# A change to a kernel

A Trainium2 kernel in Tile for eight cores. Each change is traced through the code before it is run; then its result is given, and at the end why.

## The inputs

From the reference program:

~~~python
D_MODEL = 1024
BATCH = 1
SEQ = 1024
DEPTH = 1
CHUNK = 64
Q_BLOCK = 128
ATT_WIDTH = D_MODEL // 2
N_DIFF_HEADS = 4
DIFF_HEAD_DIM = ATT_WIDTH // (2 * N_DIFF_HEADS)
GMLP_WIDTH = D_MODEL - ATT_WIDTH
N_GMLP_GROUPS = 4
GMLP_GROUP_DIM = GMLP_WIDTH // N_GMLP_GROUPS
GMLP_CHUNK = 128
IN_WIDTH = 3 * ATT_WIDTH + 2 * GMLP_WIDTH
D_FF = 2816
CONV_WIDTH = 3
ROPE_THETA = 10000.0
LN_EPS = 1e-5
DEEPNORM_ALPHA = (2 * DEPTH) ** 0.25
DEEPNORM_BETA = (8 * DEPTH) ** -0.25
kernel_name = "hybrid_diffattn_gmlp_convffn_deepnorm"
_first_inputs = setup_float32
_narrow_inputs = setup_float32
~~~

The reference program's inputs, by name, type and shape, before any split over the cores:

~~~text
x: bfloat16 [1, 1024, 1024]
w_in: bfloat16 [1, 1024, 2560]
lambda_q1: bfloat16 [1, 64]
lambda_k1: bfloat16 [1, 64]
lambda_q2: bfloat16 [1, 64]
lambda_k2: bfloat16 [1, 64]
subln_g: bfloat16 [1, 128]
gmlp_ln_g: bfloat16 [1, 512]
gmlp_ln_b: bfloat16 [1, 512]
w_spatial: bfloat16 [1, 4, 128, 128]
b_spatial: bfloat16 [1, 4, 128]
w_out: bfloat16 [1, 1024, 1024]
ln1_g: bfloat16 [1, 1024]
ln1_b: bfloat16 [1, 1024]
w_gate: bfloat16 [1, 1024, 2816]
w_up: bfloat16 [1, 1024, 2816]
conv_w: bfloat16 [1, 3, 2816]
conv_b: bfloat16 [1, 2816]
w_down: bfloat16 [1, 2816, 1024]
ln2_g: bfloat16 [1, 1024]
ln2_b: bfloat16 [1, 1024]
~~~

## The kernel

This version passes the check below.

~~~python
import math
import numpy as np
import ml_dtypes
import concourse.bass as bass
from concourse import mybir
from concourse.replica_groups import get_cc_xor_peer_info
F32 = mybir.dt.float32
BF = mybir.dt.bfloat16
ACT = mybir.ActivationFunctionType
ALU = mybir.AluOpType
AX = mybir.AxisListType
ALPHA = 2.0 ** 0.25
LAMBDA_INIT = 0.8 - 0.6 * math.exp(-0.3 * 0)
EPS = 1e-5
ALL8 = ("core_a", "core_b", "hbm")
GROUPS = [list(range(8))]
NEG = -1e30
def input_shard_spec():
    return {
        "x": (None, ALL8, None),
        "w_gate": (None, None, ALL8),
        "w_up": (None, None, ALL8),
        "conv_w": (None, None, ALL8),
        "conv_b": (None, ALL8),
    }
def _bf(a):
    return np.ascontiguousarray(np.asarray(a, dtype=np.float32).astype(ml_dtypes.bfloat16))
def _tables():
    pos = np.arange(1024, dtype=np.float64)
    inv = 1.0 / (10000.0 ** (np.arange(0, 64, 2, dtype=np.float64) / 64))
    ang = pos[None, :] * inv[:, None]
    cos = np.cos(ang)
    sin = np.sin(ang)
    trig = np.stack([cos, sin], axis=1)
    ident = np.eye(128)
    rot = np.zeros((64, 64))
    for j in range(32):
        rot[j + 32, j] = -1.0
        rot[j, j + 32] = 1.0
    sc = np.ones((1, 128))
    sc[0, :64] = 0.125
    big_r = np.zeros((128, 128))
    big_r[:64, :64] = rot
    big_r[64:, 64:] = rot
    tri = np.triu(np.ones((128, 128)))
    mats = np.stack([ident * sc, big_r * sc, tri], axis=1)
    hi = _bf(ALPHA * ident)
    lo = _bf(ALPHA * ident - hi.astype(np.float64))
    pair = np.ascontiguousarray(np.tile(np.eye(32), (4, 4)).astype(np.float32))
    return _bf(trig), _bf(ident), _bf(mats), pair, np.ascontiguousarray(np.stack([hi, lo], axis=1))
def kernel(tc, ins, outs):
    nc = tc.nc
    out = outs[0]
    trig_np, id_np, mats_np, pair_np, al_np = _tables()
    pair_d = nc.inline_tensor(pair_np, name="pair_const")
    al_d = nc.inline_tensor(al_np, name="al_const")
    trig_d = nc.inline_tensor(trig_np, name="trig_const")
    id_d = nc.inline_tensor(id_np, name="id_const")
    mats_d = nc.inline_tensor(mats_np, name="mats_const")
    E = mybir.EngineType
    x = ins["x"][0]
    w_in = ins["w_in"][0]
    pid = nc.sync.partition_id()
    head = pid // 2
    def after(later, earlier, sync=True):
        tc.add_manual_dep(later.ins, earlier.ins.name, mybir.DependencyInfo(
            mybir.DependencyClass.Sync if sync else mybir.DependencyClass.NoSync, mybir.DependencyReason.DATA), reason="order")
    with tc.sbuf_pool(name="sb", bufs=1) as pool, tc.sbuf_pool(name="wk", bufs=2) as work, \
            tc.psum_pool(name="pa", bufs=2) as pa, tc.psum_pool(name="pb", bufs=4) as pb, \
            tc.manual_schedule(engines={E.PE, E.Activation, E.DVE, E.SP, E.Pool}):
        def bank(name, dt=F32, shape=None):
            return pb.tile(shape or [128, 512], dt, name=name, tag="B")
        def wide(name):
            return pa.tile([128, 1024], F32, name=name, tag="A")
        NP, KP, NB = 4, 2, 4
        ident = pool.tile([128, 128], BF, name="ident")
        nc.scalar.dma_start(out=ident[:], in_=id_d[:, :])
        mats = pool.tile([128, 3, 128], BF, name="mats")
        nc.scalar.dma_start(out=mats[:], in_=mats_d[:, :, :])
        nc.scalar.preload_act_table_set("natural_log_exp_and_others")
        x_own = pool.tile([128, 1024], BF, name="x_own")
        nc.sync.dma_start(out=x_own[:], in_=x[:, :])
        w_qk = pool.tile([128, 8, 128], BF, name="w_qk")
        w_v = pool.tile([128, 8, 128], BF, name="w_v")
        trig = pool.tile([128, 2, 1024], BF, name="trig")
        nc.sync.dma_start(out=w_qk[:, :, 0:64], in_=w_in[:, bass.ds(pid * 64, 64)].rearrange("(k p) c -> p k c", p=128))
        nc.sync.dma_start(out=w_qk[:, :, 64:128], in_=w_in[:, bass.ds(pid * 64 + 512, 64)].rearrange("(k p) c -> p k c", p=128))
        nc.sync.dma_start(out=trig[0:32], in_=trig_d[:, :, :])
        nc.sync.dma_start(out=w_v[:], in_=w_in[:, bass.ds(head * 128 + 1024, 128)].rearrange("(k p) c -> p k c", p=128))
        vec = pool.tile([29, 128], BF, name="vec")
        nc.vector.memset(vec[:], 0.0)
        CB = 16
        nc.sync.dma_start(out=vec[0:8, :], in_=ins["ln1_g"][0].rearrange("(k p) -> k p", p=128))
        nc.sync.dma_start(out=vec[8:16, :], in_=ins["ln1_b"][0].rearrange("(k p) -> k p", p=128))
        for ft, n in ((0, 128), (1, 128), (2, 96)):
            nc.sync.dma_start(out=vec[CB + 3 * ft:CB + 3 + 3 * ft, 0:n], in_=ins["conv_w"][0, :, ft * 128:ft * 128 + n])
        nc.sync.dma_start(out=vec[CB + 9:CB + 11, :], in_=ins["conv_b"][0, 0:256].rearrange("(t f) -> t f", f=128))
        nc.sync.dma_start(out=vec[CB + 11:CB + 12, 0:96], in_=ins["conv_b"][0:1, 256:352])
        nc.sync.dma_start(out=vec[28:29, :], in_=ins["subln_g"][0:1, :])
        w_zb = [pool.tile([128, 8, 512], BF, name=f"w_zb{h}", tag=f"w_zb{h}") for h in range(2)]
        al_id = pool.tile([128, 2, 128], BF, name="al_id")
        w_sp = pool.tile([128, 4, 128], BF, name="w_sp")
        bs_row = pool.tile([1, 512], BF, name="bs_row")
        lg_bc = pool.tile([128, 512], BF, name="lg_bc")
        lb_bc = pool.tile([128, 512], BF, name="lb_bc")
        gated = []
        def load_zb(h):
            return nc.sync.dma_start(out=w_zb[h][:],
                                     in_=w_in[:, 1536 + h * 512:2048 + h * 512].rearrange("(k p) c -> p k c", p=128))
        gated.append(load_zb(1))
        nc.sync.dma_start(out=w_sp[:], in_=ins["w_spatial"][0].rearrange("g t s -> t g s"))
        nc.sync.dma_start(out=bs_row[:], in_=ins["b_spatial"].rearrange("o g t -> o (g t)"))
        load_zb(0)
        nc.sync.dma_start(out=al_id[:], in_=al_d[:, :, :])
        nc.sync.dma_start(out=lg_bc[:], in_=ins["gmlp_ln_g"][0:1, :].broadcast_to([128, 512]))
        nc.sync.dma_start(out=lb_bc[:], in_=ins["gmlp_ln_b"][0:1, :].broadcast_to([128, 512]))
        w_o = pool.tile([128, 8, 1024], BF, name="w_o")
        for h in (1, 0):
            nc.sync.dma_start(out=w_o[:, 4 * h:4 * h + 4, :],
                              in_=ins["w_out"][0, 512 * h:512 * h + 512, :].rearrange("(k p) c -> p k c", p=128))
        w_g = pool.tile([128, 8, 352], BF, name="w_g")
        w_u = pool.tile([128, 8, 352], BF, name="w_u")
        zero = pool.tile([128, 512], BF, name="zero")
        nc.vector.memset(zero[:], 0.0)
        neghalf = pool.tile([128, 4], F32, name="neghalf")
        nc.vector.memset(neghalf[:], -0.5)
        negm = pool.tile([128, 8, 128], BF, name="negm")
        nc.vector.memset(negm[:], 0.0)
        v_aug = pool.tile([128, 8, 129], BF, name="v_aug")
        nc.vector.memset(v_aug[:, :, 128:129], 1.0)
        eps = pool.tile([128, 1], F32, name="eps")
        nc.vector.memset(eps[:], EPS)
        qmask = pool.tile([128, 4], F32, name="qmask")
        nc.gpsimd.memset(qmask[:], 0.0)
        for e in range(4):
            nc.gpsimd.memset(qmask[32 * e:32 * e + 32, e:e + 1], 1.0)
        ones = pool.tile([128, 128], BF, name="ones")
        nc.vector.memset(ones[:], 1.0)
        qk_aug = pool.tile([128, 2, 1024], BF, name="qk_aug")
        qv = qk_aug[96:97, 0, :].rearrange("p (b c) -> p b c", c=128)
        kv = qk_aug[96:97, 1, :].rearrange("p (b c) -> p b c", c=128)
        o_send = pool.tile([128, 8, 128], BF, name="o_send")
        o_recv = pool.tile([128, 8, 128], BF, name="o_recv")
        x1T_send = pool.tile([128, 8, 128], BF, name="x1T_send")
        KORD = (0, 1, 4, 5, 2, 3, 6, 7)
        h_send = [pool.tile([128, 1024], BF, name=f"h_send{i}") for i in range(3)]
        h_recv = [pool.tile([128, 8, 128], BF, name=f"h_recv{i}") for i in range(3)]
        y_send = [pool.tile([128, 256], BF, name=f"y_send{b}") for b in range(NB)]
        xT = pool.tile([128, NP, 8, KP, 128], BF, name="xT", tag="xT")
        lamv = pool.tile([128, 4, 64], BF, name="lamv")
        xoT = pool.tile([128, 8, 128], BF, name="xoT")
        pT = pool.tile([128, 8, 1024], BF, name="pT", tag="pT")
        with tc.collective(replica_groups=GROUPS, sems=NP + 1, shared_outs=[xT[:], o_recv[:]]) as cc:
            def warm(n):
                wm = wide("warm")
                for i in range(n):
                    nc.tensor.matmul(wm[:, 0:512], zero[:, 0:128], zero[:], start=True, stop=True)
            warm(4)
            for i in range(NP):
                tp = bank("tp", BF, [128, KP, 128])
                for n in range(KP):
                    k = i * KP + n
                    nc.tensor.transpose(tp[:, n, :], x_own[:, k * 128:k * 128 + 128], ident[:])
                dst = xoT[:, i * KP:i * KP + KP, :]
                if i % 2 == 0:
                    nc.vector.tensor_copy(dst, tp[:])
                else:
                    nc.scalar.copy(dst, tp[:])
                inc = cc.remote_dma_broadcast_einops(xT[:, i], dst, remote_sem=cc.sems[i], repeat="R p k f -> S p R k f")
                cc.wait_inc(cc.sems[i], inc, acquire=[xT[:, i]])
            warm(11)
            nc.vector.tensor_copy(trig[32:64], trig[0:32])
            nc.vector.tensor_copy(trig[64:128], trig[0:64])
            nc.gpsimd.memset(qk_aug[64:97, :, :], 0.0)
            nc.gpsimd.memset(qk_aug[64:65, 1, :], 1.0)
            nc.gpsimd.memset(qv[:, :, 0:64], NEG)
            nc.gpsimd.memset(kv[:, :, 64:128], 1.0)
            for i, n in enumerate(["lambda_q1", "lambda_k1", "lambda_q2", "lambda_k2"]):
                nc.gpsimd.dma_start(out=lamv[:, i, :], in_=ins[n][0:1, :].broadcast_to([128, 64]))
            nc.gpsimd.memset(h_send[2][96:128, :], 0.0)
            def turn(h, qk_ps):
                cs = slice(h * 512, h * 512 + 512)
                qk_sb = work.tile([128, 512], BF, name="qk_sb")
                nc.scalar.copy(qk_sb[:], qk_ps[:])
                qa = work.tile([128, 512], BF, name="qa")
                qb = work.tile([128, 512], BF, name="qb")
                nc.vector.tensor_tensor(qa[:], qk_sb[:], trig[:, 0, cs], ALU.mult)
                nc.vector.tensor_tensor(qb[:], qk_sb[:], trig[:, 1, cs], ALU.mult)
                return qa, qb
            v_todo = [(p, rb, n) for p in range(NP) for rb in range(8) for n in range(KP)]
            def v_proj(count):
                for _ in range(min(count, len(v_todo))):
                    p, rb, n = v_todo.pop(0)
                    o = rb % 4 * 128
                    nc.tensor.matmul(v_ps[rb // 4][:, o:o + 128], xT[:, p, rb, n, :], w_v[:, p * KP + n, :],
                                     start=False, stop=(p == NP - 1 and n == KP - 1 and rb % 4 == 3))
            def v_copy(h):
                nc.scalar.copy(v_aug[:, 4 * h:4 * h + 4, 0:128], v_ps[h][:].rearrange("p (b c) -> p b c", b=4))
            def scores(i, s_ps, o):
                qs = slice(i * 128, i * 128 + 128)
                for c0 in range(0, i * 128, 512):
                    c1 = min(c0 + 512, i * 128)
                    nc.tensor.matmul(s_ps[:, o + c0:o + c1], qk_aug[0:65, 0, qs], qk_aug[0:65, 1, c0:c1], start=True, stop=True)
                nc.tensor.matmul(s_ps[:, o + i * 128:o + i * 128 + 128], qk_aug[0:97, 0, qs], qk_aug[0:97, 1, qs], start=True, stop=True)
            def row_max(i, s_ps, o):
                nc.vector.tensor_reduce(negm[:, i, 64:65], s_ps[:, o:o + i * 128 + 128], AX.X, ALU.max, negate=True)
            def put_max(i0, i1):
                m_ps = bank("m_ps")
                for i in range(i0, i1):
                    nc.tensor.matmul(m_ps[:, (i - i0) * 128:(i - i0) * 128 + 128], negm[:, i, :], ident[:], start=True, stop=True)
                put = nc.vector.tensor_copy if i0 == 6 else nc.scalar.copy
                put(qk_aug[64:65, 0, i0 * 128:i1 * 128], m_ps[64:65, 0:(i1 - i0) * 128])
            def s_mm(js, i0, i1):
                st = bank("st_ps")
                o = 0
                for j in js:
                    ks = slice(j * 128, j * 128 + 128)
                    q0 = max(j, i0) * 128
                    if j >= i0:
                        nc.tensor.matmul(st[:, o:o + 128], qk_aug[0:97, 1, ks], qk_aug[0:97, 0, ks], start=True, stop=True)
                        o += 128
                        q0 += 128
                    w = i1 * 128 - q0
                    if w:
                        nc.tensor.matmul(st[:, o:o + w], qk_aug[0:65, 1, ks], qk_aug[0:65, 0, q0:i1 * 128], start=True, stop=True)
                        o += w
                return st
            def s_exp(js, i0, i1, st):
                if js[-1] <= i0 and len(js) > 1:
                    w = (i1 - i0) * 128
                    nc.scalar.activation(pT[:, js[0]:js[-1] + 1, i0 * 128:i1 * 128],
                                         st[:, 0:len(js) * w].rearrange("p (j q) -> p j q", q=w), ACT.Exp)
                    return
                o = 0
                for j in js:
                    q0 = max(j, i0) * 128
                    w = i1 * 128 - q0
                    nc.scalar.activation(pT[:, j, q0:i1 * 128], st[:, o:o + w], ACT.Exp)
                    o += w
            def probs(js, i0, i1):
                s_exp(js, i0, i1, s_mm(js, i0, i1))
            rec = pool.tile([128, 8], F32, name="rec")
            def attend_mm(o_ps, i, js):
                for j in js:
                    nc.tensor.matmul(o_ps[:, i % 2, 0:129], pT[:, j, i * 128:i * 128 + 128], v_aug[:, j, :],
                                     start=(j == 0), stop=(j == i))
            def attend(i0):
                o_ps = (o_w[:, i0 * 128:i0 * 128 + 512] if i0 % 4 == 0 else bank("o_b")[:]).rearrange("p (n c) -> p n c", n=2)
                for i in (i0, i0 + 1):
                    attend_mm(o_ps, i, range(i + 1))
                attend_out(o_ps, i0)
            def attend_out(o_ps, i0):
                nc.vector.reciprocal(rec[:, i0:i0 + 2], o_ps[:, :, 128])
                nc.vector.tensor_tensor(o_send[:, i0:i0 + 2, :], o_ps[:, :, 0:128],
                                        rec[:, i0:i0 + 2].unsqueeze(2).broadcast_to([128, 2, 128]), ALU.mult)
            lp = pool.tile([128, 2, 64], F32, name="lp")
            ls = pool.tile([128, 2], F32, name="ls")
            le = pool.tile([128, 2], F32, name="le")
            nlam = pool.tile([128, 1], F32, name="nlam")
            qk_ps = [bank("qk0"), bank("qk1")]
            v_ps = [bank("v0"), bank("v1")]
            for h in range(2):
                nc.tensor.matmul(v_ps[h][:], zero[:, 0:128], zero[:], start=True, stop=False)
            for p in range(NP):
                for h in range(2):
                    for n in range(KP):
                        k = p * KP + n
                        m = nc.tensor.matmul(qk_ps[h][:], w_qk[:, k, :], xT[:, p, 4 * h:4 * h + 4, n, :], start=(k == 0), stop=(k == 7))
                        if p == 0 and h == 0 and n == 0:
                            after(gated[0], m)
                if p < NP - 1:
                    v_proj(7)
            ab = [turn(0, qk_ps[0]), turn(1, qk_ps[1])]
            v_proj(13)
            rp0 = [bank("rpq"), bank("rpk")]
            for n in range(2):
                for t in range(2):
                    nc.tensor.matmul(rp0[t][64 * t:64 * t + 64, :], mats[:, n, 64 * t:64 * t + 64], ab[0][n][:],
                                     start=(n == 0), stop=(n == 1), tile_position=(0, 64 * t))
            v_proj(4)
            rp1 = wide("rp1")[:, 0:512]
            for n in range(2):
                nc.tensor.matmul(rp1, mats[:, n, :], ab[1][n][:], start=(n == 0), stop=(n == 1))
            nc.scalar.copy(qk_aug[0:64, 0, 0:512], rp0[0][0:64, :])
            nc.vector.tensor_copy(qk_aug[0:64, 1, 0:512], rp0[1][64:128, :])
            for t in range(2):
                nc.scalar.copy(qk_aug[0:64, t, 512:1024], rp1[64 * t:64 * t + 64, :])
            s01, s2, s3 = wide("s01"), bank("s2"), bank("s3")
            scores(0, s01, 0)
            scores(1, s01, 512)
            scores(2, s2, 0)
            scores(3, s3, 0)
            row_max(0, s01, 0)
            row_max(1, s01, 512)
            row_max(2, s2, 0)
            row_max(3, s3, 0)
            def score_max(i):
                sw = wide("s_w")
                scores(i, sw, 0)
                row_max(i, sw, 0)
            v_proj(8)
            score_max(4)
            v_proj(8)
            score_max(5)
            v_proj(64)
            v_copy(0)
            put_max(0, 4)
            v_copy(1)
            zg = bank("zg")
            def g_mm(k0, k1):
                for k in range(k0, k1):
                    nc.tensor.matmul(zg[:], xoT[:, k, :], w_zb[1][:, k, :], start=(k == 0), stop=(k == 7))
            score_max(6)
            probs([0], 0, 4)
            probs([1, 3], 0, 4)
            put_max(4, 6)
            score_max(7)
            g_mm(0, 2)
            probs([2], 0, 4)
            probs([0, 1], 4, 6)
            probs([2, 3], 4, 6)
            g_mm(2, 4)
            put_max(6, 8)
            nc.vector.tensor_tensor(lp[:], lamv[:, 0::2, :], lamv[:, 1::2, :], ALU.mult)
            nc.vector.tensor_reduce(ls[:], lp[:], AX.X, ALU.add)
            probs([4, 5], 4, 6)
            g_mm(4, 5)
            probs([0, 1], 6, 8)
            o_w = wide("o_w")
            attend(0)
            probs([2, 3], 6, 8)
            probs([4, 5], 6, 8)
            attend(2)
            probs([6, 7], 6, 8)
            nc.scalar.activation(le[:], ls[:], ACT.Exp)
            attend(4)
            nc.vector.tensor_tensor(nlam[:], le[:, 1:2], le[:, 0:1], ALU.subtract)
            nc.vector.tensor_scalar(nlam[:], nlam[:], -LAMBDA_INIT, None, ALU.add)
            o_x = wide("o_x")[:].rearrange("p (n c) -> p n c", n=2)
            attend_mm(o_x, 6, range(4))
            attend_mm(o_x, 7, range(4))
            attend_mm(o_x, 6, range(4, 7))
            attend_mm(o_x, 7, range(4, 8))
            attend_out(o_x, 6)
            zu = wide("zu")
            def u_mm(g):
                for k in range(8):
                    nc.tensor.matmul(zu[:, g * 128:g * 128 + 128], w_zb[0][:, k, g * 128:g * 128 + 128], xoT[:, k, :],
                                     start=(k == 0), stop=(k == 7))
            inc = cc.remote_dma_broadcast_einops(o_recv[:], o_send[:], remote_sem=cc.sems[NP], rearrange="R p S f -> S p R f")
            o_trig = cc.last_trigger
            cc.wait_inc(cc.sems[NP], inc, acquire=[o_recv[:]])
            g_mm(5, 8)
            wsT = pool.tile([128, 4, 128], BF, name="wsT")
            tpw = bank("tpw", BF, [128, 4, 128])
            for g in range(4):
                nc.tensor.transpose(tpw[:, g, :], w_sp[:, g, :], ident[:])
            vec_ps = bank("vec_ps", BF, [128, 64])
            nc.tensor.transpose(vec_ps[:, 0:29], vec[:], ident[0:29, 0:29])
            nc.vector.tensor_tensor(wsT[:], tpw[:], mats[:, 2, :].unsqueeze(1).broadcast_to([128, 4, 128]), ALU.mult)
            cols = pool.tile([128, 29], F32, name="cols")
            nc.vector.tensor_copy(cols[:], vec_ps[:, 0:29])
            sub_g = pool.tile([128, 1], F32, name="sub_g")
            nc.vector.tensor_scalar(sub_g[:], cols[:, 28:29], 1.0 - LAMBDA_INIT, None, ALU.mult)
            nc.scalar.preload_act_table_set("gelu_and_others")
            for g in range(4):
                u_mm(g)
            vg = pool.tile([128, 512], BF, name="vg")
            nc.scalar.activation(vg[:], zg[:], ACT.Gelu)
            uT = pool.tile([128, 512], BF, name="uT")
            nc.scalar.activation(uT[:], zu[:, 0:512], ACT.Gelu)
            nc.scalar.preload_act_table_set("natural_log_exp_and_others")
        d = nc.sync.dma_start(out=w_g[:], in_=ins["w_gate"][0].rearrange("(k p) c -> p k c", p=128))
        after(d, o_trig)
        nc.sync.dma_start(out=w_u[:], in_=ins["w_up"][0].rearrange("(k p) c -> p k c", p=128))
        bc = {}
        for n in ("ln1_g", "ln1_b"):
            bc[n] = pool.tile([128, 1024], BF, name=n + "_bc")
            nc.sync.dma_start(out=bc[n][:], in_=ins[n][0:1, :].broadcast_to([128, 1024]))
        for n in ("ln2_g", "ln2_b"):
            bc[n] = pool.tile([128, 256], BF, name=n + "_bc")
            for e in range(4):
                nc.sync.dma_start(out=bc[n][32 * e:32 * e + 32, :], in_=ins[n][0:1, 256 * e:256 * e + 256].broadcast_to([32, 256]))
        pair = pool.tile([128, 128], F32, name="pair")
        nc.sync.dma_start(out=pair[:], in_=pair_d[:, :])
        x1T = pool.tile([128, NP, 8, KP, 128], BF, name="x1T", tag="xT")
        w_d2 = pool.tile([96, 8, 1024], BF, name="w_d2", tag="pT")
        w_d = pool.tile([128, 8, 2, 1024], BF, name="w_d")
        wd_src = ins["w_down"][0].rearrange("(r f) d -> r f d", r=8)
        def load_d(r):
            return nc.sync.dma_start(out=w_d[:, r, :, :], in_=wd_src[r, 0:256, :].rearrange("(t p) d -> p t d", p=128))
        for r in range(2):
            load_d(r)
        with tc.collective(replica_groups=GROUPS, sems=NP + 3, shared_outs=[x1T[:], *[t[:] for t in h_recv]]) as cc:
            sems = list(cc.sems)
            catT = pool.tile([128, 8, 128], BF, name="catT")
            sg6 = pool.tile([128, 4, 6], F32, name="sg6")
            mv = pool.tile([128, 4, 2], F32, name="mv")
            rs = pool.tile([128, 4], F32, name="rs")
            for g in range(4):
                nc.vector.bn_stats(sg6[:, g, :], vg[:, g * 128:g * 128 + 128])
            for g in range(4):
                nc.vector.bn_aggr(mv[:, g, :], sg6[:, g, :])
            nc.gpsimd.tensor_scalar(rs[:], mv[:, :, 1], EPS, None, ALU.add)
            nc.gpsimd.tensor_tensor(rs[:], rs[:], neghalf[:], ALU.pow)
            mixs = [bank("mix0"), bank("mix1")]
            for h in range(2):
                for n in range(2):
                    nc.tensor.matmul(mixs[h][:], al_id[:, n, :], x_own[:, h * 512:h * 512 + 512], start=(n == 0), stop=False)
            def mix_mm(h, k, last=False):
                nc.tensor.matmul(mixs[h][:], catT[:, k, :], w_o[:, k, h * 512:h * 512 + 512], start=False, stop=last)
            gate = wide("gate")[:, 0:512]
            nc.tensor.matmul(gate, ones[0:1, :], bs_row[:], start=True, stop=False)
            vn = pool.tile([128, 4, 128], BF, name="vn")
            od = pool.tile([128, 4, 128], F32, name="od")
            sq = pool.tile([128, 4, 128], BF, name="sq")
            ss = pool.tile([128, 4], F32, name="ss")
            for e in range(2):
                nc.vector.scalar_tensor_tensor(od[:, 2 * e:2 * e + 2, :], o_recv[:, 4 * e + 1:4 * e + 4:2, :], nlam[:],
                                               o_recv[:, 4 * e:4 * e + 3:2, :], ALU.mult, ALU.add)
            for g in range(4):
                nc.vector.scalar_tensor_tensor(sq[:, g, :], od[:, g, :], 1.0, od[:, g, :], ALU.mult, ALU.mult, accum_out=ss[:, g:g + 1])
            nc.scalar.activation(ss[:], ss[:], ACT.Ln, bias=eps[:], scale=1.0 / 128)
            nc.scalar.activation(ss[:], ss[:], ACT.Exp, scale=-0.5)
            for g in range(4):
                nc.vector.tensor_scalar(vn[:, g, :], vg[:, g * 128:g * 128 + 128], mv[:, g, 0:1], rs[:, g:g + 1],
                                        ALU.subtract, ALU.mult)
            vnf = vn[:].rearrange("p g d -> p (g d)")
            nc.vector.tensor_tensor(vnf, vnf, lg_bc[:], ALU.mult)
            nc.vector.tensor_tensor(vnf, vnf, lb_bc[:], ALU.add)
            odn = pool.tile([128, 4, 128], BF, name="odn")
            for g in range(4):
                if g == 3:
                    nc.vector.tensor_scalar(odn[:, g, :], od[:, g, :], ss[:, g:g + 1], None, ALU.mult)
                else:
                    nc.scalar.activation(odn[:, g, :], od[:, g, :], ACT.Copy, scale=ss[:, g:g + 1])
            warm(5)
            for g in range(4):
                nc.tensor.matmul(gate[:, g * 128:g * 128 + 128], vn[:, g, :], wsT[:, g, :], start=False, stop=(g == 3))
            warm(1)
            for e in range(2):
                nc.vector.tensor_tensor(catT[:, 4 + 2 * e:6 + 2 * e, :].rearrange("p g t -> p (g t)"), gate[:, 256 * e:256 * e + 256],
                                        uT[:, 256 * e:256 * e + 256], ALU.mult)
            tpa = [bank("tpa0", BF, [128, 2, 128]), bank("tpa1", BF, [128, 2, 128])]
            for g in (0, 1, 2, 3):
                nc.tensor.transpose(tpa[g // 2][:, g % 2, :], odn[:, g, :], ident[:])
            nc.scalar.activation(catT[:, 0:2, :], tpa[0][:], ACT.Copy, scale=sub_g[:])
            nc.scalar.activation(catT[:, 2:4, :], tpa[1][:], ACT.Copy, scale=sub_g[:])
            for k in range(4, 8):
                for h in range(2):
                    mix_mm(h, k)
            for h in range(2):
                for k in range(4):
                    mix_mm(h, k, k == 3)
            warm(6)
            def stats(acc, name):
                s6 = pool.tile([128, 2, 6], F32, name=name + "_s6")
                m2 = pool.tile([128, 2], F32, name=name + "_m2")
                for h in range(2):
                    nc.vector.bn_stats(s6[:, h, :], acc[h][:])
                nc.vector.bn_aggr(m2[:], s6[:])
                rst = pool.tile([128, 1], F32, name=name + "_rst")
                nc.scalar.activation(rst[:], m2[:, 1:2], ACT.Ln, bias=eps[:])
                nc.scalar.activation(rst[:], rst[:], ACT.Exp, scale=-0.5)
                return m2, rst
            m1, rst1 = stats(mixs, "l1")
            nb = pool.tile([128, 1], F32, name="nb")
            nc.vector.scalar_tensor_tensor(nb[:], m1[:, 0:1], -1.0, rst1[:], ALU.mult, ALU.mult)
            xn = pool.tile([128, 1024], BF, name="xn")
            for e in range(2):
                es = slice(e * 256, e * 256 + 256)
                fs = slice(512 + e * 256, 768 + e * 256)
                nc.vector.tensor_scalar(xn[:, es], mixs[0][:, es], m1[:, 0:1], rst1[:], ALU.subtract, ALU.mult)
                nc.scalar.activation(xn[:, fs], mixs[1][:, es], ACT.Identity, bias=nb[:], scale=rst1[:])
            tpx = []
            for i in range(NP):
                tpx.append(bank("tpx", BF, [128, KP, 128]))
                for n in range(KP):
                    k = KORD[i * KP + n]
                    nc.tensor.transpose(tpx[i][:, n, :], xn[:, k * 128:k * 128 + 128], ident[:])
            warm(8)
            for i in range(NP):
                for n in range(KP):
                    q = i * KP + n
                    k = KORD[q]
                    if i % 2 == 0:
                        nc.vector.tensor_scalar(x1T_send[:, q, :], tpx[i][:, n, :], cols[:, k:k + 1], cols[:, 8 + k:9 + k], ALU.mult, ALU.add)
                    else:
                        nc.scalar.activation(x1T_send[:, q, :], tpx[i][:, n, :], ACT.Identity, bias=cols[:, 8 + k:9 + k], scale=cols[:, k:k + 1])
            nc.scalar.preload_act_table_set("silu_and_others")
            for i in range(NP):
                inc = cc.remote_dma_broadcast_einops(x1T[:, i], x1T_send[:, i * KP:i * KP + KP, :], remote_sem=sems[i],
                                                     repeat="R p k f -> S p R k f")
                cc.wait_inc(sems[i], inc, acquire=[x1T[:, i]])
            x_trig = cc.last_trigger
            for r in range(2, 8):
                d = load_d(r)
                if r == 2:
                    after(d, x_trig)
            nc.sync.dma_start(out=w_d2[:], in_=wd_src[:, 256:352, :].rearrange("r p d -> p r d"))
            t1 = pool.tile([128, 1024], F32, name="t1", tag="t1")
            ax1 = pool.tile([128, 1024], BF, name="ax1")
            nc.vector.tensor_tensor(t1[:], xn[:], bc["ln1_g"][:], ALU.mult)
            nc.vector.tensor_tensor(t1[:], t1[:], bc["ln1_b"][:], ALU.add)
            nc.vector.tensor_scalar(ax1[:], t1[:], ALPHA, None, ALU.mult)
            y_buf = [pool.tile([128, 2, 8, 256], BF, name=f"y_buf{b}", tag=f"w_zb{b}") for b in range(2)]
            y_all = [y_buf[b // 2][:, b % 2] for b in range(NB)]
            for b in range(2):
                nc.gpsimd.memset(y_buf[b][:], 0.0)
            def rhs_of(q, h):
                return x1T[:, q // KP, 4 * h:4 * h + 4, q % KP, :]
            def send_h(ft):
                inc = cc.remote_dma_broadcast_einops(h_recv[ft][:], h_send[ft][:].rearrange("p (s f) -> p s f", s=8),
                                                     remote_sem=sems[NP + ft], rearrange="R p S f -> S p R f")
                cc.wait_inc(sems[NP + ft], inc, acquire=[h_recv[ft][:]])
            def conv(ft, n, gp):
                cb = CB + 3 * ft
                yc = work.tile([128, 1024], F32, name="yc")
                nc.scalar.activation(yc[0:n, :], gp[0:n, :], ACT.Identity, bias=cols[0:n, CB + 9 + ft:CB + 10 + ft], scale=cols[0:n, cb + 2:cb + 3])
                nc.vector.scalar_tensor_tensor(yc[0:n, 1:1024], gp[0:n, 0:1023], cols[0:n, cb + 1:cb + 2], yc[0:n, 1:1024], ALU.mult, ALU.add)
                nc.vector.scalar_tensor_tensor(yc[0:n, 2:1024], gp[0:n, 0:1022], cols[0:n, cb:cb + 1], yc[0:n, 2:1024], ALU.mult, ALU.add)
                return yc
            def full_tile(ft):
                fs = slice(ft * 128, ft * 128 + 128)
                gp = wide("gp")
                ups = [bank("up0"), bank("up1")]
                def mm(w, dst, q, h):
                    nc.tensor.matmul(dst, w[:, KORD[q], fs], rhs_of(q, h), start=(q == 0), stop=(q == 7))
                step = KP if ft == 0 else 8
                for q0 in range(0, 8, step):
                    for h in range(2):
                        for q in range(q0, q0 + step):
                            mm(w_g, gp[:, h * 512:h * 512 + 512], q, h)
                    if ft == 0:
                        for h in range(2):
                            for q in range(q0, q0 + step):
                                mm(w_u, ups[h][:], q, h)
                if ft != 0:
                    for h in range(2):
                        for q in range(8):
                            mm(w_u, ups[h][:], q, h)
                yc = conv(ft, 128, gp)
                sg = work.tile([128, 1024], BF, name="sg")
                nc.scalar.activation(sg[:], yc[:], ACT.Silu)
                for h in range(2):
                    hs = slice(h * 512, h * 512 + 512)
                    nc.vector.tensor_tensor(h_send[ft][:, hs], ups[h][:], sg[:, hs], ALU.mult)
                send_h(ft)
            def packed_tile():
                gp = wide("gp")
                uc = bank("uc")
                for h in range(2):
                    hs = slice(h * 512, h * 512 + 512)
                    for q in range(8):
                        for e in range(4):
                            w, f0 = (w_g, 256 + 32 * e) if e < 3 else (w_u, 320)
                            nc.tensor.matmul(gp[32 * e:32 * e + 32, hs], w[:, KORD[q], f0:f0 + 32], rhs_of(q, h),
                                             start=(q == 0), stop=(q == 7), tile_position=(0, 32 * e))
                for q in range(8):
                    for h in range(2):
                        nc.tensor.matmul(uc[64 * h:64 * h + 64, :], w_u[:, KORD[q], 256:320], rhs_of(q, h),
                                         start=(q == 0), stop=(q == 7), tile_position=(0, 64 * h))
                yc = conv(2, 96, gp)
                sg = work.tile([128, 1024], BF, name="sg")
                sh = pool.tile([128, 512], BF, name="sh")
                nc.scalar.activation(sg[0:64, 0:512], yc[0:64, 0:512], ACT.Silu)
                nc.scalar.activation(sh[64:128, :], yc[0:64, 512:1024], ACT.Silu)
                nc.scalar.activation(sg[96:128, :], yc[64:96, :], ACT.Silu)
                nc.vector.tensor_tensor(h_send[2][0:64, 0:512], uc[0:64, :], sg[0:64, 0:512], ALU.mult)
                nc.vector.tensor_tensor(h_send[2][0:64, 512:1024], uc[64:128, :], sh[64:128, :], ALU.mult)
                nc.vector.tensor_tensor(h_send[2][64:96, :], gp[96:128, :], sg[96:128, :], ALU.mult)
                send_h(2)
            full_tile(0)
            packed_tile()
            full_tile(1)
            nc.scalar.preload_act_table_set("natural_log_exp_and_others")
            dns = [bank(f"dn{b}", F32, [128, 256]) for b in range(NB)]
            def down_mm(b, lhsT, rhs, **kw):
                for e in range(4):
                    nc.tensor.matmul(dns[b][32 * e:32 * e + 32, :], lhsT[:, 32 * b:32 * b + 32], rhs(slice(256 * e, 256 * e + 256)),
                                     tile_position=(0, 32 * e), **kw)
            def down(b, ft):
                if ft == 0:
                    down_mm(b, ident[:], lambda es: ax1[:, es], start=True, stop=False)
                n = 128 if ft < 2 else 96
                for r in range(8):
                    down_mm(b, h_recv[ft][0:n, r, :], lambda es: w_d[:, r, ft, es] if ft < 2 else w_d2[:, r, es],
                            start=False, stop=(ft == 1 and r == 7))
            mq = [pool.tile([128, 4, 6], F32, name=f"mq{b}") for b in range(NB)]
            def row_stats(b):
                s6 = pool.tile([128, 6], F32, name=f"s6_{b}")
                nc.vector.bn_stats(s6[:], dns[b][:])
                nc.vector.tensor_tensor(mq[b][:], s6[:].unsqueeze(1).broadcast_to([128, 4, 6]),
                                        qmask[:].unsqueeze(2).broadcast_to([128, 4, 6]), ALU.mult)
            def norm2(b):
                pm = wide("pm")
                nc.tensor.matmul(pm[:, 0:24], pair[:], mq[b][:].rearrange("p e s -> p (e s)"), start=True, stop=True)
                mr = pool.tile([128, 2], F32, name=f"mr{b}")
                rst = pool.tile([128, 1], F32, name=f"rst2_{b}")
                nc.vector.bn_aggr(mr[:], pm[:, 0:24].rearrange("p (e s) -> p e s", s=6))
                nc.scalar.activation(rst[:], mr[:, 1:2], ACT.Ln, bias=eps[:])
                nc.scalar.activation(rst[:], rst[:], ACT.Exp, scale=-0.5)
                yn = work.tile([128, 256], F32, name="yn")
                nc.vector.scalar_tensor_tensor(yn[:], dns[b][:], mr[:, 0:1], bc["ln2_g"][:], ALU.subtract, ALU.mult)
                nc.vector.scalar_tensor_tensor(y_send[b][:], yn[:], rst[:], bc["ln2_b"][:], ALU.mult, ALU.add)
            for b in range(2):
                down(b, 0)
                down(b, 2)
            down(0, 1)
            row_stats(0)
            down(1, 1)
            row_stats(1)
            norm2(0)
            down(2, 0)
            norm2(1)
            down(2, 2)
            down(2, 1)
            row_stats(2)
            down(3, 0)
            norm2(2)
            down(3, 2)
            down(3, 1)
            row_stats(3)
            norm2(3)
        with tc.collective(replica_groups=GROUPS, sems=NB, shared_outs=[t[:] for t in y_buf]) as cc:
            for b in range(NB):
                for arm in tc.SwitchCoreId([E.Pool], n=128):
                    rank = arm.logical % 8
                    to = get_cc_xor_peer_info(arm.logical, rank)
                    cc.remote_dma(y_all[b][:, rank, :], y_send[b][:], remote_sem=cc.sems[b],
                                  pid=to.peer_pid, routing_id=to.peer_routing_id, dma_engine_mask=to.peer_dma_mask)
                    if rank == 0:
                        got = sum(bin(get_cc_xor_peer_info(arm.logical + r, r).peer_dma_mask).count("1") for r in range(8))
                        cc.wait_inc(cc.sems[b], got, acquire=[y_all[b]])
                dst = out[0].rearrange("(k b r) (e c) -> b e r k c", b=NB, r=32, e=4)
                for e in range(4):
                    nc.sync.dma_start(out=dst[b, e], in_=y_all[b][32 * e:32 * e + 32])
~~~

## The check

Each version is built for the chip and then run in the instruction-level simulator with its race detector on. The run must end, and the outputs must be finite and agree with the reference within bounds. A version can fail by a data race, a semaphore race, a deadlock, NaN or inf, wrong values, a read of memory that it has not written, or a refusal by the build. The simulator fills memory that was never written with NaN and refuses most reads of bytes that still belong to an earlier tile. Tile gives a tile its slot at its first write; tiles of one tag take their slots in the order in which the code first writes them, while other ready work may be reordered; a deadlock over slots is found when the kernel is built.

## Change 1, to the kernel above

~~~diff
--- before.py
+++ after.py
@@ -195,7 +195,7 @@
                     nc.tensor.matmul(v_ps[rb // 4][:, o:o + 128], xT[:, p, rb, n, :], w_v[:, p * KP + n, :],
                                      start=False, stop=(p == NP - 1 and n == KP - 1 and rb % 4 == 3))
             def v_copy(h):
-                nc.scalar.copy(v_aug[:, 4 * h:4 * h + 4, 0:128], v_ps[h][:].rearrange("p (b c) -> p b c", b=4))
+                nc.gpsimd.tensor_copy(v_aug[:, 4 * h:4 * h + 4, 0:128], v_ps[h][:].rearrange("p (b c) -> p b c", b=4))
             def scores(i, s_ps, o):
                 qs = slice(i * 128, i * 128 + 128)
                 for c0 in range(0, i * 128, 512):
@@ -302,29 +302,30 @@
             score_max(4)
             v_proj(8)
             score_max(5)
+            put_max(0, 4)
+            v_proj(3)
+            score_max(6)
+            v_proj(3)
+            probs([0], 0, 4)
+            probs([1, 3], 0, 4)
+            score_max(7)
+            put_max(4, 6)
+            probs([2], 0, 4)
             v_proj(64)
             v_copy(0)
-            put_max(0, 4)
             v_copy(1)
+            probs([0, 1], 4, 6)
+            probs([2, 3], 4, 6)
             zg = bank("zg")
             def g_mm(k0, k1):
                 for k in range(k0, k1):
                     nc.tensor.matmul(zg[:], xoT[:, k, :], w_zb[1][:, k, :], start=(k == 0), stop=(k == 7))
-            score_max(6)
-            probs([0], 0, 4)
-            probs([1, 3], 0, 4)
-            put_max(4, 6)
-            score_max(7)
             g_mm(0, 2)
-            probs([2], 0, 4)
-            probs([0, 1], 4, 6)
-            probs([2, 3], 4, 6)
-            g_mm(2, 4)
             put_max(6, 8)
             nc.vector.tensor_tensor(lp[:], lamv[:, 0::2, :], lamv[:, 1::2, :], ALU.mult)
             nc.vector.tensor_reduce(ls[:], lp[:], AX.X, ALU.add)
             probs([4, 5], 4, 6)
-            g_mm(4, 5)
+            g_mm(2, 4)
             probs([0, 1], 6, 8)
             o_w = wide("o_w")
             attend(0)
~~~

### Trace

1. The diff, hunk by hunk.
 - `v_copy`: `nc.scalar.copy` becomes `nc.gpsimd.tensor_copy`; destination `v_aug` in SBUF, source `v_ps[h][:]`, a tile from `bank(...)`.
 - Before `v_proj(64)`: `put_max(0, 4)`, `score_max(6)`, `probs([0], 0, 4)`, `probs([1, 3], 0, 4)`, `score_max(7)`, `put_max(4, 6)` and `probs([2], 0, 4)` move up, with two `v_proj(3)` between them. Tags A and B are touched.
 - `v_copy(0)` and `v_copy(1)` come after `v_proj(64)`, then two probs calls, then `zg = bank("zg")`.
 - `g_mm(0, 2)`, `g_mm(2, 4)`, `g_mm(4, 5)` become `g_mm(0, 2)` and `g_mm(2, 4)`. The later `g_mm(5, 8)` is untouched.

2. `v_copy` operands. `v_ps = [bank("v0"), bank("v1")]`, and `bank` returns `pb.tile(...)`, with `pb` made by `tc.psum_pool(name="pb", bufs=4)`. So the source is PSUM, shape [128, 512] F32. Is the new engine able to read it? The Trainium skill's page "PSUM — Partial Sum Buffer" states that GpSimd has neither read nor write access to PSUM, and that any GpSimd operation with a PSUM operand fails the compiler back end's verifier. The call is explicit `nc.gpsimd`, not `nc.any`, so no engine is chosen on its behalf. The manual schedule includes `E.Pool`, which orders instructions but does not move them. Both calls, h = 0 and h = 1, carry the fault on every schedule.

3. Does the kernel elsewhere give Pool a PSUM operand? Its other compute calls are `memset` on `qmask`, `qk_aug`, `h_send[2]`, `y_buf`, and `tensor_scalar`/`tensor_tensor` on `rs`, `mv` and `neghalf`: all from `pool`, an SBUF pool. Nothing printed stands against step 2.

4. Count of `v_proj`. `v_todo` holds 4·8·2 = 64 entries. Taken: 7·3 = 21, then 13 gives 34, 4 gives 38, 8 gives 46, 8 gives 54, 3 gives 57, 3 gives 60, and `v_proj(64)` takes the last 4. All are issued before `v_copy(0)`. The sum is complete.

5. Slots of tag B, four buffers. `qk0`, `qk1`, `v0`, `v1` fill them. `rpq`, `rpk` follow the qk pair, then `s2`, `s3` follow the rp pair. v0 and v1 stay live until the two copies. In the new order `put_max(0, 4)` takes one B slot after `row_max(2)`, and the probs tiles take the slots of m_ps and s3 in turn, s3's released by `row_max(3)`, the others by the scalar copies and exponentials. Can a tile need v0's slot before `v_copy`? If slots rotate strictly, a later tile of the tag would take v0's slot while v0 still waits for later matmuls on the same PE queue. The pool description says allocation is from a free pool, and the passing code already puts `rpq`, `rpk`, `s2`, `s3` through two slots while v0 and v1 live; that sequence shows four tiles through the two non-v slots. Free-pool allocation lets `m_ps` take a freed one, so no cycle is shown.

6. Tag A, two buffers. `rp1`, `s01`, then s_w for 4, 5, 6, 7. Each s_w is freed by its `row_max` on the vector engine, whose inputs precede it. That closes.

7. Data for the moved probs. `probs([0], 0, 4)` reads `qk_aug[64:65, 0, 0:512]`, written by `put_max(0, 4)`, now earlier. `put_max(4, 6)` reads `negm` for 4 and 5, written by `score_max(4)` and `score_max(5)`. `probs([0, 1], 4, 6)` follows it. `put_max(6, 8)` follows `score_max(7)`. All names have a writer first.

8. `g_mm` count. Before: 0–2, 2–4, 4–5, 5–8. After: 0–2, 2–4, then 5–8. Index 4 is missing: `zg` loses `xoT[:, 4, :]` times `w_zb[1][:, 4, :]`. The group still opens at k = 0 and closes at k = 7, so no accumulation flag is lost. The eighth of the gate's contraction over D_MODEL is absent, so `vg` would be finite and wrong, were the kernel to run.

9. Weighing. Two faults stand. The omitted k = 4 product would give wrong values after a run. The PSUM operand on GpSimd stands in the instruction itself and is met when the kernel is built for the chip, before any simulation. The forecast is a refusal by the build, with wrong values behind it.

Verdict before the run: the build refuses it (chance of passing: 2 in 100).

### Result

The version was refused by the build.

~~~text
ValueError: I-417 (InstTensorCopy): ins[0], tensor 'v0_251', is in PSUM, which the Pool engine (nc.gpsimd) cannot read or write, and the compiler refuses it. Issue this instruction on nc.vector or nc.scalar, or give it a tensor in SBUF
~~~

## Why change 1 failed

Another version passed the same check. Against the failing version:

~~~diff
--- before.py
+++ after.py
@@ -195,7 +195,7 @@
                     nc.tensor.matmul(v_ps[rb // 4][:, o:o + 128], xT[:, p, rb, n, :], w_v[:, p * KP + n, :],
                                      start=False, stop=(p == NP - 1 and n == KP - 1 and rb % 4 == 3))
             def v_copy(h):
-                nc.gpsimd.tensor_copy(v_aug[:, 4 * h:4 * h + 4, 0:128], v_ps[h][:].rearrange("p (b c) -> p b c", b=4))
+                nc.vector.tensor_copy(v_aug[:, 4 * h:4 * h + 4, 0:128], v_ps[h][:].rearrange("p (b c) -> p b c", b=4))
             def scores(i, s_ps, o):
                 qs = slice(i * 128, i * 128 + 128)
                 for c0 in range(0, i * 128, 512):
@@ -313,20 +313,19 @@
             probs([2], 0, 4)
             v_proj(64)
             v_copy(0)
-            v_copy(1)
             probs([0, 1], 4, 6)
             probs([2, 3], 4, 6)
+            put_max(6, 8)
+            v_copy(1)
+            probs([4, 5], 4, 6)
             zg = bank("zg")
             def g_mm(k0, k1):
                 for k in range(k0, k1):
                     nc.tensor.matmul(zg[:], xoT[:, k, :], w_zb[1][:, k, :], start=(k == 0), stop=(k == 7))
             g_mm(0, 2)
-            put_max(6, 8)
+            probs([0, 1], 6, 8)
             nc.vector.tensor_tensor(lp[:], lamv[:, 0::2, :], lamv[:, 1::2, :], ALU.mult)
             nc.vector.tensor_reduce(ls[:], lp[:], AX.X, ALU.add)
-            probs([4, 5], 4, 6)
-            g_mm(2, 4)
-            probs([0, 1], 6, 8)
             o_w = wide("o_w")
             attend(0)
             probs([2, 3], 6, 8)
@@ -351,7 +350,7 @@
             inc = cc.remote_dma_broadcast_einops(o_recv[:], o_send[:], remote_sem=cc.sems[NP], rearrange="R p S f -> S p R f")
             o_trig = cc.last_trigger
             cc.wait_inc(cc.sems[NP], inc, acquire=[o_recv[:]])
-            g_mm(5, 8)
+            g_mm(2, 8)
             wsT = pool.tile([128, 4, 128], BF, name="wsT")
             tpw = bank("tpw", BF, [128, 4, 128])
             for g in range(4):
~~~

The rule comes from the skill page "PSUM — Partial Sum Buffer" and is repeated by the message: GpSimd has no PSUM port, and an instruction with a PSUM operand on it is refused.

The change turned `v_copy` into `nc.gpsimd.tensor_copy(v_aug[:, 4 * h:4 * h + 4, 0:128], v_ps[h][:].rearrange(...))`. The source is `v_ps = [bank("v0"), bank("v1")]`, and `bank` allocates from `pb`, opened as `tc.psum_pool(name="pb", bufs=4)`. The destination `v_aug` is in SBUF and legal, so only the input offends.

The call names its engine outright, so nothing reroutes it. `v_copy(0)` is issued first, which fits the message: I-417, `ins[0]`, tensor `v0_251`. `v_copy(1)` has the same operand kind on `v1` and would be refused likewise (not run).

The moved `put_max`, `score_max` and `probs` calls play no part in the message.

In the kernel before the change the same source was read by `nc.scalar.copy`, and ScalarE may read PSUM. The repair writes `nc.vector.tensor_copy`; VectorE may read PSUM as well. That cures the fault.

On a chip. The build refuses this version, so no program exists and nothing reaches a chip.

The trace in hindsight. The forecast was right. Step 2 decided it, through the PSUM pool behind `bank` and the explicit `nc.gpsimd`. 

Step 8's second fault is real in the code: index 4 is left out between `g_mm(2, 4)` and `g_mm(5, 8)`. Its effect on the values was not run. The passing version lacks it, since `g_mm(0, 2)` and `g_mm(2, 8)` cover all eight indices.

Step 5 rested on the free-pool description and on the earlier kernel's passage of four tiles through two slots, and step 2's remark on `manual_schedule` on a guess about the builder. The refusal settles neither. The passing version keeps the early `put_max(0, 4)` and the `probs` calls ahead of `v_copy(0)` and builds, which speaks for step 5's conclusion.

To carry over. When a copy is moved to `nc.gpsimd`, trace each operand to the pool that allocated it, and reject the move if any comes from a PSUM pool. When accumulation calls are re-split, also add up their index ranges, including the call left unedited further down.
